# A change to a kernel

A Trainium2 kernel in Tile for eight cores. Each change is traced through the code before it is run; then its result is given, and at the end why.

## The inputs

From the reference program:

~~~python
D_MODEL = 1024
BATCH = 1
SEQ = 256
DEPTH = 2
GRID_W = 64
CTX_LEN = 256
D_CONV = D_MODEL // 4
CONV_K = 3
D_GMLP = D_MODEL // 4
GMLP_GROUPS = 4
GMLP_CHUNK = 128
HEAD_DIM = 64
N_HEADS = D_MODEL // 128
N_KV_HEADS = N_HEADS // 4
Q_PER_KV = N_HEADS // N_KV_HEADS
WINDOW = 128
ATT_BLOCK = 128
ROPE_BASE = 10000.0
N_BRANCH = 3
D_FF_DENSE = ((8 * D_MODEL // 3) + 255) // 256 * 256
N_EXPERTS = 8
TOP_K = 2
D_FF_EXPERT = 7 * D_MODEL // 2
N_DENSE = (DEPTH + 1) // 2
N_MOE = DEPTH // 2
EPS = 1e-6
NEG_INF = -1e30
OFF_CONV = 0
OFF_GMLP = OFF_CONV + 3 * D_CONV
OFF_Q = OFF_GMLP + 2 * D_GMLP
OFF_K = OFF_Q + N_HEADS * HEAD_DIM
OFF_V = OFF_K + N_KV_HEADS * HEAD_DIM
OFF_GATE = OFF_V + N_KV_HEADS * HEAD_DIM
D_IN = OFF_GATE + N_BRANCH * D_MODEL
KV_W = N_KV_HEADS * HEAD_DIM
kernel_name = "hybrid_parallel_conv_gmlp_swa_moe_dit"
_drawn_inputs = setup_float32
def setup_float32(seed: int = 0) -> dict:
    key = jax.random.key(0)
    ks = jax.random.split(key, 24)
    f32 = jnp.float32
    def nrm(k, shape, scale):
        return jax.random.normal(k, shape, f32) * scale
    D = D_MODEL
    return {
        "x": nrm(ks[0], (BATCH, SEQ, D), 1.0),
        "c": nrm(ks[1], (BATCH, D), 1.0),
        "ctx": nrm(ks[2], (BATCH, CTX_LEN, D), 1.0),
        "c_ctx": nrm(ks[3], (D,), 1.0),
        "w_mod": nrm(ks[4], (DEPTH, D, 6 * D), 0.5 * D ** -0.5),
        "b_mod": nrm(ks[5], (DEPTH, 6 * D), 0.01),
        "norm1_g": 1.0 + nrm(ks[6], (DEPTH, D), 0.05),
        "norm2_g": 1.0 + nrm(ks[7], (DEPTH, D), 0.05),
        "w_in": nrm(ks[8], (DEPTH, D, D_IN), D ** -0.5),
        "conv_w": nrm(ks[9], (DEPTH, CONV_K, D_CONV), CONV_K ** -0.5),
        "gmlp_ws": nrm(ks[10], (DEPTH, GMLP_GROUPS, GMLP_CHUNK, GMLP_CHUNK), GMLP_CHUNK ** -0.5),
        "gmlp_b": 1.0 + nrm(ks[11], (DEPTH, GMLP_GROUPS, GMLP_CHUNK), 0.05),
        "attn_sink": nrm(ks[12], (DEPTH, N_HEADS), 0.5),
        "w_br_conv": nrm(ks[13], (DEPTH, D_CONV, D), D_CONV ** -0.5),
        "w_br_gmlp": nrm(ks[14], (DEPTH, D_GMLP, D), D_GMLP ** -0.5),
        "w_br_attn": nrm(ks[15], (DEPTH, N_HEADS * HEAD_DIM, D), (N_HEADS * HEAD_DIM) ** -0.5),
        "w_out": nrm(ks[16], (DEPTH, D, D), D ** -0.5),
        "ffn_w_gu": nrm(ks[17], (N_DENSE, D, 2 * D_FF_DENSE), D ** -0.5),
        "ffn_w_d": nrm(ks[18], (N_DENSE, D_FF_DENSE, D), D_FF_DENSE ** -0.5),
        "moe_router": nrm(ks[19], (N_MOE, D, N_EXPERTS), D ** -0.5),
        "moe_w_gu": nrm(ks[20], (N_MOE, N_EXPERTS, D, 2 * D_FF_EXPERT), D ** -0.5),
        "moe_w_d": nrm(ks[21], (N_MOE, N_EXPERTS, D_FF_EXPERT, D), D_FF_EXPERT ** -0.5),
        "final_norm_g": 1.0 + nrm(ks[22], (D,), 0.05),
    }
def setup_float32(seed=0):
    import zlib
    import numpy as np
    out = dict(_drawn_inputs(seed))
    spreads = {}
    factors = {'ctx': 11.53, 'gmlp_b': 4.459, 'attn_sink': 50.546}
    for name, (base, spread) in spreads.items():
        noise = np.random.default_rng([zlib.crc32(name.encode()), seed]).standard_normal(out[name].shape)
        drawn = base * np.exp(spread * noise) if base else spread * noise
        out[name] = __import__('jax').numpy.asarray(drawn.astype(out[name].dtype))
    for name, factor in factors.items():
        out[name] = (out[name] * factor).astype(out[name].dtype)
    return out
def setup_inputs():
    return {k: jnp.asarray(v).astype(jnp.bfloat16) for k, v in setup_float32(0).items()}
~~~

## The kernel

This version passes the check below. Parts that the changes do not touch are left out, as marked.

~~~python
from contextlib import ExitStack
import numpy as np
from concourse import mybir
import concourse.bass as bass
from concourse.masks import make_identity
ALL = ("core_a", "core_b", "hbm")
BF = mybir.dt.bfloat16
F32 = mybir.dt.float32
U32 = mybir.dt.uint32
I32 = mybir.dt.int32
ALU = mybir.AluOpType
ACT = mybir.ActivationFunctionType
AX = mybir.AxisListType
G = [list(range(8))]
EPS = 1e-6
NE = 4
NEG = -1e30
def input_shard_spec():
    return {
        "w_mod": (None, None, ALL),
        "b_mod": (None, ALL),
        "norm2_g": (None, ALL),
# ... lines 23 to 47 left out
def kernel(tc, ins, outs):
    nc = tc.nc
    with ExitStack() as es:
        _body(nc, tc, ins, outs, es)
def _body(nc, tc, ins, outs, es):
    P = es.enter_context(tc.tile_pool(name="const", bufs=1))
    PS = es.enter_context(tc.psum_pool(name="ps", bufs=1))
    def ptile(shape, dt, name):
        return P.tile(shape, dt, name=name)
    ex = ExitStack()
    E_ = ex.enter_context(tc.tile_pool(name="early", bufs=1))
    W = ex.enter_context(tc.tile_pool(name="work", bufs=2))
    def etile(shape, dt, name):
        return E_.tile(shape, dt, name=name)
    def mm():
        return PS.tile([128, 512], F32, name="mm", tag="mm", bufs=5)
    def tp():
        return PS.tile([128, 1024], BF, name="tp", tag="tp", bufs=2)
    def sm():
        return PS.tile([128, 512], F32, name="sm", tag="sm", bufs=1)
    V, S, T = nc.vector, nc.scalar, nc.tensor
# ... lines 69 to 75 left out
    wmod = [E_.tile([128, 8, 768], BF, name="wmod0", tag="big", bufs=2), None]
# ... lines 77 to 106 left out
    def kc(l, off, w):
        return win[l, :, bass.ds(off, w)].rearrange("(k p) c -> p k c", p=128)
    LW = [{}, {}]
    def pieces(out, l, off, w, step):
        for k in range(0, 8, step):
            nc.sync.dma_start(out=out[:, k:k + step], in_=win[l, k * 128:(k + step) * 128, bass.ds(off, w)].rearrange("(k p) c -> p k c", p=128))
    def load_first(l, step):
# ... lines 114 to 116 left out
        else:
            lb = P.tile([128, 3, 8, 128], BF, name="lb", tag="acts1")
# ... lines 119 to 137 left out
    def load_second(l):
        d = LW[l]
        ga = (etile([128, 8, 384], BF, f"wga{l}") if l == 0 else P.tile([128, 8, 384], BF, name="wga1", tag="acts0"))[:]
        for j in range(3):
            pieces(ga[:, :, j * 128:j * 128 + 128], l, pid * 128 + (2048 + 1024 * j), 128, 2)
        br = etile([128, 8, 128], BF, f"wbrn{l}")
        nc.sync.dma_start(out=br[:, 0:2, :], in_=ins["w_br_conv"][l].rearrange("(k p) c -> p k c", p=128))
# ... lines 145 to 148 left out
        for k in range(0, 8, 2):
            nc.sync.dma_start(out=wo[:, k:k + 2, :], in_=ins["w_out"][l, k * 128:(k + 2) * 128].rearrange("(k p) c -> p k c", p=128))
        d.update(ga=ga, br=br, wo=wo)
    def prep_first(l):
        d = LW[l]
        sv = d["qk"].rearrange("p k (b two i) -> p (k b) two i", two=2, i=16)
        dv = d["rt"].rearrange("p k (b two i) -> p (k b) two i", two=2, i=16)
        V.tensor_copy(dv[:, :, 0, :], sv[:, :, 1, :])
        V.tensor_copy(dv[:, :, 1, :], sv[:, :, 0, :])
        skn = ptile([128, 1], F32, f"skn{l}")
        V.tensor_scalar_mul(skn[:], d["sk"][:], -1.0)
        skp = ptile([128, 1], F32, f"skp{l}")
        V.tensor_copy(skp[:], d["sk"][:])
        cwf = ptile([32, 3], F32, f"cwf{l}")
        V.tensor_copy(cwf[:], d["cw"][:])
        pt = tp()
        T.transpose(pt[:, 0:128], d["gw"][:], ident[:])
        gwt = ptile([128, 128], BF, f"gwt{l}")
        V.tensor_copy(gwt[:], pt[:, 0:128])
        cwd = ptile([32, 3, 32], BF, f"cwd{l}")
        for j in range(3):
            V.tensor_scalar_mul(cwd[:, j, :], ident[0:32, 0:32], cwf[:, j:j + 1])
        d.update(skn=skn, skp=skp, cwd=cwd, gwt=gwt)
    def prep_second(l):
        br = LW[l]["br"]
        wb = (etile if l == 0 else ptile)([128, 8, 128], BF, f"wbr{l}")
        for half in range(2):
            pm = mm()
            for j in range(4):
                a = half * 4 + j
                o = pm[:, j * 128:(j + 1) * 128]
                if a < 4:
                    for c2 in range(2):
                        T.matmul(o[64 * c2:64 * c2 + 64, :], lhsT=i32[:, a % 2, :], rhs=br[:, (a // 2) * 2 + c2, :], start=True, stop=True)
                else:
                    for c4 in range(4):
                        T.matmul(o[32 * c4:32 * c4 + 32, :], lhsT=i64[:, a - 4, :], rhs=br[:, 4 + c4, :], start=True, stop=True, skip_group_check=True)
            S.copy(wb[:, half * 4:half * 4 + 4, :], pm[:].rearrange("p (a c) -> p a c", a=4))
        LW[l]["wb"] = wb
    load_first(0, 8)
    xo = []
    for s in range(2):
        t = etile([128, 2, 128], BF, f"xo{s}")
        nc.sync.dma_start(out=t[:], in_=xsrc[s][:, bass.ds(pid * 128, 128)].rearrange("(t p) d -> p t d", p=128))
        xo.append(t)
    load_second(0)
    bufs = {}
# ... lines 196 to 199 left out
        bufs[n] = phys[b]
    for n in ("m0", "m1", "gst0", "gst1"):
        bufs[n] = phys[n] = ptile([128, 8, 24 if n == "gst0" else 12], F32, n)
    for n in ("st10", "st11", "st20", "st21", "st3", "st4"):
        bufs[n] = phys[n] = ptile([128, 8, 2], F32, n)
    cc = es.enter_context(tc.collective(replica_groups=G, shared_outs=[b[:] for b in phys.values()], sems=len(bufs)))
    sems = dict(zip(bufs, cc.sems))
    def xch(name, src, **kw):
        inc = cc.remote_dma_broadcast_einops(bufs[name][:], src, remote_sem=sems[name], **kw)
        cc.wait_inc(sems[name], inc, acquire=[bufs[name][:]])
        return bufs[name]
    AG = dict(repeat="R p f -> S p R f")
    A2A = dict(rearrange="R p S f -> S p R f")
    def rsqrt(v, n, name, mid=()):
        y = ptile([128, n], F32, f"rstd{name}")
        nc.gpsimd.tensor_tensor(out=y[:], in0=v, in1=nhalf[:, 0:n], op=ALU.pow)
        for f in mid:
            f()
        return y
# ... lines 219 to 234 left out
    ET = mybir.EngineType
    order = es.enter_context(ExitStack())
    order.enter_context(tc.manual_schedule(engines={ET.PE, ET.Activation, ET.DVE, ET.Pool}))
    sil = W.tile([16, 128], F32, name="sil")
# ... lines 239 to 247 left out
    M = [None, None]
    own = [None, None]
    SH = [None, None]
    def ada(l):
        pm = sm()
        for j in range(6):
            for k in range(8):
                T.matmul(pm[:, j * 2:j * 2 + 2], lhsT=wmod[l][:, k, j * 128:(j + 1) * 128], rhs=cTv[:, k, :], start=(k == 0), stop=(k == 7))
        mo = ptile([128, 6, 2], F32, f"mown{l}")
        b = cols[:, 16 + 6 * l:22 + 6 * l]
        for w in range(2):
            V.tensor_add(mo[:, :, w], pm[:, 0:12].rearrange("p (j w) -> p j w", w=2)[:, :, w], b)
        buf = xch(f"m{l}", mo[:].rearrange("p j w -> p (j w)"), **AG)
        M[l] = buf[:].rearrange("p r (j w) -> p (r j) w", w=2)
    def ada_tail(l):
        o = ptile([128, 6, 2], F32, f"own{l}")
        src = M[l].rearrange("p (a d) w -> p a d w", d=8)[:, :, bass.ds(pid, 1), :]
        nc.sync.dma_start(out=o[:].rearrange("p a (o w) -> p a o w", o=1), in_=src)
        own[l] = o
        shb = ptile([128, 2, 8, 2], BF, f"shb{l}")
        for i in range(2):
            V.tensor_copy(shb[:, i], M[l][:, i * 24:i * 24 + 8, :])
        SH[l] = shb
# ... lines 271 to 273 left out
    ssq = W.tile([128, 4], F32, name="ssq")
    junk = E_.tile([128, 2, 1024], BF, name="junk")
# ... lines 276 to 278 left out
    vv = W.tile([128, 4], F32, name="vv")
# ... lines 280 to 287 left out
    def turn(s, hk):
        pt = mm()
        ptv = pt[:].bitcast(BF).rearrange("p (k n) -> p k n", k=4)
        for k in range(4):
            for t in range(2):
                kk = hk * 4 + k
                T.transpose(ptv[:, k, t * 128:(t + 1) * 128], xin[s][:, t, kk * 128:(kk + 1) * 128], ident[:])
        return ptv
    def settle(s, hk, ptv):
        for k in range(4):
            kk = hk * 4 + k
            if hk:
                S.activation(h[s][:, kk, :], ptv[:, k, :], ACT.Identity, scale=a1[:, s, kk:kk + 1], bias=M[0][:, kk, s:s + 1])
            else:
                V.tensor_scalar(h[s][:, kk, :], ptv[:, k, :], a1[:, s, kk:kk + 1], M[0][:, kk, s:s + 1], ALU.mult, ALU.add)
# ... lines 303 to 310 left out
    def proj(ps, wt, hh, n=256, c0=0, c1=128, bias=None):
        for k in range(8):
            T.matmul(ps, lhsT=wt[:, k, c0:c1], rhs=hh[:, k, 0:n], start=(k == 0), stop=(k == 7 and bias is None))
        if bias is not None:
            T.matmul(ps, lhsT=bias[0][:, bias[2] + c0:bias[2] + c1], rhs=bias[1][:], start=False, stop=True)
    kT, vS = {}, {}
    gstat = {}
# ... lines 318 to 333 left out
    def first_shift(s, ps, full, srow, brow):
        pq, pv, pc = ps
        for j in range(2 if s == 0 else 1):
            T.matmul(pq[:, j * 256:(j + 1) * 256], lhsT=brow[:, j * 128:(j + 1) * 128], rhs=srow, start=False, stop=True, skip_group_check=True)
        nv = 96 if full else 64
        for t in range(2):
            T.matmul(pv[:, t * 128:t * 128 + nv], lhsT=srow[:, t * 128:(t + 1) * 128], rhs=brow[:, 256:256 + nv], start=False, stop=True, skip_group_check=True)
        if full:
            T.matmul(pc[:, 0:256], lhsT=brow[:, 352:480], rhs=srow, start=False, stop=True, skip_group_check=True)
    kT, vS, qT, yS, uS, vgS, gstat, gA = {}, {}, {}, {}, {}, {}, {}, {}
    def take_qk(l, s, pq, rb=None):
        nm = f"{l}{s}"
        q = W.tile([64, 256], BF, name="q", tag="q")
        k_ = ptile([64, 256], BF, f"kT{nm}")
        if s == 0:
            tb = tab
            if rb is not None:
                tb = W.tile([128, 2, 256], F32, name="tabr")
                V.tensor_mul(tb[:], tab[:], rb.unsqueeze(1).to_broadcast([128, 2, 256]))
            t1 = W.tile([128, 2, 256], F32, name="t1")
            V.tensor_mul(t1[:], pq[:].rearrange("p (j n) -> p j n", j=2), tb[:])
            V.tensor_add(q[:], t1[0:64, 0, :], t1[0:64, 1, :])
            V.tensor_add(k_[:], t1[64:128, 0, :], t1[64:128, 1, :])
        elif rb is not None:
            V.tensor_mul(k_[:], pq[64:128, 0:256], rb[64:128, :])
        else:
            V.tensor_copy(q[:], pq[0:64, 0:256])
            S.copy(k_[:], pq[64:128, 0:256])
        qT[nm], kT[nm] = q, k_
    def take_v(l, s, pv, full, rs=None):
        nm = f"{l}{s}"
        v = ptile([128, 2, 64], BF, f"v{nm}")
        vg = W.tile([128, 2, 32], F32, name="vg", tag="vg") if l == 0 else ptile([128, 2, 32], F32, "vg1")
        pvv = pv[:].rearrange("p (t c) -> p t c", c=128)
        if rs is None:
            if full:
                S.activation(vg[:], pvv[:, 0:2, 64:96], ACT.Gelu_apprx_tanh)
            V.tensor_copy(v[:], pvv[:, 0:2, 0:64])
        else:
            for t in range(2):
                if full:
                    S.activation(vg[:, t, :], pvv[:, t, 64:96], ACT.Gelu_apprx_tanh, scale=rs[:, t:t + 1])
        vS[nm], vgS[nm] = v, vg
        if full:
            for t in range(2):
                V.bn_stats(gstat[l][:, s * 12 + t * 6:s * 12 + t * 6 + 6], vg[:, t, :])
        if rs is not None:
            for t in range(2):
                S.activation(v[:, t, :], pvv[:, t, 0:64], ACT.Copy, scale=rs[:, t:t + 1])
    CV = {}
    def take_cu(l, s, pc, rb=None, rb2=None):
        nm = f"{l}{s}"
        u = W.tile([64, 256], BF, name="u", tag="u") if rb is None else None
        hs = W.tile([32, 256], F32, name="hs")
        bg = W.tile([32, 256], F32, name="bg")
        ch = W.tile([32, 258], BF, name="ch")
# ... lines 390 to 401 left out
    def take_u(l, s, pc, rb):
        u = W.tile([64, 256], BF, name="u", tag="u")
        ut = W.tile([64, 256], F32, name="ut")
        V.tensor_mul(ut[32:64, :], pc[96:128, 0:256], rb[96:128, :])
        S.activation(u[32:64, :], ut[32:64, :], ACT.Gelu_apprx_tanh)
        uS[f"{l}{s}"] = u
    def branches(l, s):
        nm = f"{l}{s}"
        if nm not in yS:
            yS[nm] = (etile if l == 0 else ptile)([128, 256], BF, f"ys{nm}")
        return yS[nm]
    def conv(l, s):
        nm = f"{l}{s}"
        ch, bg = CV[nm]
        y = branches(l, s)
        pcv = mm()
        for j in range(3):
            T.matmul(pcv[0:32, 0:256], lhsT=LW[l]["cwd"][:, j, :], rhs=ch[:, j:j + 256], start=(j == 0), stop=(j == 2))
        V.tensor_mul(y[0:32, :], bg[:], pcv[0:32, 0:256])
    def gates_mm(l, s, hh, stop=True, parts=((0, 2), (2, 3))):
        pgs = []
        for j0, j1 in parts:
            pg = mm()
            for j in range(j0, j1):
                for k in range(8):
                    T.matmul(pg[:, (j - j0) * 256:(j - j0 + 1) * 256], lhsT=LW[l]["ga"][:, k, j * 128:(j + 1) * 128], rhs=hh[:, k, :], start=(k == 0 and (stop or j == j0)), stop=(stop and k == 7), skip_group_check=not stop)
            pgs.append(pg)
        return pgs
    def warm(n):
        pw = mm()
        for _ in range(n):
            T.matmul(pw[:, 0:256], lhsT=ident[:], rhs=iota[:], start=True, stop=True)
    def gates_shift(pgs, srow, brow):
        for j in range(3):
            T.matmul(pgs[j // 2][:, (j % 2) * 256:(j % 2 + 1) * 256], lhsT=brow[:, j * 128:j * 128 + 128], rhs=srow, start=False, stop=True, skip_group_check=True)
    def gates_act(l, s, pgs, rb=None):
        ga = (etile if l == 0 else ptile)([128, 3, 256], BF, f"ga{l}{s}")
        for (j0, j1), pg in zip(((0, 2), (2, 3)), pgs):
            n = j1 - j0
            src = pg[:, 0:n * 256].rearrange("p (j n) -> p j n", j=n)
            if rb is not None:
                gt = W.tile([128, 2, 256], F32, name="gt")
                V.tensor_mul(gt[:, 0:n, :], src, rb.unsqueeze(1).to_broadcast([128, n, 256]))
                src = gt[:, 0:n, :]
            S.activation(ga[:, j0:j1, :], src, ACT.Tanh, scale=0.5)
        gA[f"{l}{s}"] = ga
    GL = {}
    def gmlp_stats(l, n, mid=()):
        stv = bufs[f"gst{l}"][:].rearrange("p r (t c) -> p t r c", c=6)
        mv = W.tile([128, n, 2], F32, name="mv")
        for t in range(n):
            V.bn_aggr(mv[:, t, :], stv[:, t])
        ve = W.tile([128, n], F32, name="ve")
        V.tensor_scalar_add(ve[:], mv[:, :, 1], EPS)
        GL[l] = mv, rsqrt(ve[:], n, f"G{l}", mid)
    def gmlp_vn(l, s):
        mv, rs = GL[l]
        vn = W.tile([128, 2, 32], BF, name="vn")
        for t in range(2):
            c = s * 2 + t
            V.tensor_scalar(vn[:, t, :], vgS[f"{l}{s}"][:, t, :], mv[:, c, 0:1], rs[:, c:c + 1], ALU.subtract, ALU.mult)
        pg = sm()
        for t in range(2):
            T.matmul(pg[32:64, t * 128:(t + 1) * 128], lhsT=vn[:, t, :], rhs=LW[l]["gwt"][:], start=True, stop=True)
        return pg
    def gmlp_out(l, s, pg):
        nm = f"{l}{s}"
        sp = W.tile([64, 256], F32, name="sp")
        V.tensor_add(sp[32:64, :].rearrange("p (t n) -> p t n", t=2), pg[32:64, 0:256].rearrange("p (t n) -> p t n", t=2), LW[l]["gb"][32:64, :].unsqueeze(1).to_broadcast([32, 2, 128]))
        V.tensor_mul(yS[nm][32:64, :], sp[32:64, :], uS[nm][32:64, :])
    def scores(l, s, n):
        ps = mm()
        qs = qT[f"{l}{s}"][:, n * 128:(n + 1) * 128]
        if s == 0:
            mc = 128 if n == 0 else 0
            T.matmul(ps[:, 0:256], lhsT=qs, rhs=kT[f"{l}0"][:], start=True, stop=False, skip_group_check=True)
            T.matmul(ps[:, mc:mc + 128], lhsT=ident[:], rhs=msk[:, n, :], start=False, stop=True, skip_group_check=True)
            T.matmul(ps[:, 256:512], lhsT=qs, rhs=kT[f"{l}1"][:], start=True, stop=True, skip_group_check=True)
        else:
            T.matmul(ps[:, 0:256], lhsT=qs, rhs=kT[f"{l}1"][:], start=True, stop=True)
        return ps
    def smax_m(l, s, ps):
        w = 512 if s == 0 else 256
        mx = W.tile([128, 1], F32, name="mx", bufs=2)
        V.reduce_max(mx[:], ps[:, 0:w], axis=AX.X)
        nm_ = W.tile([128, 1], F32, name="nm", bufs=2)
        V.tensor_scalar(nm_[:], mx[:], -0.125, LW[l]["skn"][:, 0:1], ALU.mult, ALU.min)
        return ps, nm_, w
    def smax_e(l, x):
        ps, nm_, w = x
        p = W.tile([128, 512], BF, name="p", bufs=2)
        sm_ = W.tile([128, 1], F32, name="sme", bufs=2)
        es_ = W.tile([128, 1], F32, name="es", bufs=2)
        S.activation(es_[:], LW[l]["skp"][:], ACT.Exp, bias=nm_[:, 0:1])
        S.activation(p[:, 0:w], ps[:, 0:w], ACT.Exp, scale=0.125, bias=nm_[:, 0:1], accum_out=sm_[:])
        return p, sm_, es_, w
    def smax_a(l, s, ps):
        return smax_e(l, smax_m(l, s, ps))
    def smax_b(x):
        p, sm_, es_, w = x
        V.tensor_add(sm_[:], sm_[:], es_[:])
        iv = W.tile([128, 1], F32, name="iv", bufs=2)
        V.reciprocal(iv[:], sm_[:])
        pb = W.tile([128, 512], BF, name="pb", bufs=2)
        V.tensor_scalar_mul(pb[:, 0:w], p[:, 0:w], iv[:, 0:1])
        pt = tp()
        for j in range(w // 128):
            T.transpose(pt[:, j * 128:(j + 1) * 128], pb[:, j * 128:(j + 1) * 128], ident[:])
        return pt, w
    def av_a(x):
        pt, w = x
        pT = W.tile([128, 512], BF, name="pT", bufs=2)
        V.tensor_copy(pT[:, 0:w], pt[:, 0:w])
        return pT, w
    def av_b(l, s, n, x):
        pT, w = x
        nk = w // 128
        po = mm()
        vs = ([vS[f"{l}0"][:, 0, :], vS[f"{l}0"][:, 1, :]] if s == 0 else []) + [vS[f"{l}1"][:, 0, :], vS[f"{l}1"][:, 1, :]]
        for j in range(nk):
            T.matmul(po[64:128, 0:128], lhsT=vs[j], rhs=pT[:, j * 128:(j + 1) * 128], start=(j == 0), stop=(j == nk - 1))
        S.copy(branches(l, s)[64:128, n * 128:(n + 1) * 128], po[64:128, 0:128])
    def send_y(l, s):
        return xch(f"y{l}{s}", yS[f"{l}{s}"][:], repeat="R (a b) f -> S (R b) a f", sizes={"a": 8})
    def mixed(l, s):
        nm = f"{l}{s}"
        ya, ga = bufs["y" + nm], gA[nm]
        mix = P.tile([128, 256], BF, name="mx" + nm, tag=f"mx{s}")
        t = []
        for j, (a0, a1_) in enumerate(((0, 2), (2, 4), (4, 8))):
            pb = mm()
            for a in range(a0, a1_):
                T.matmul(pb[:, 0:256], lhsT=LW[l]["wb"][:, a, :], rhs=ya[:, a, :], start=(a == a0), stop=(a == a1_ - 1))
            m_ = W.tile([128, 256], F32, name=f"mg{j}")
            V.scalar_tensor_tensor(m_[:], ga[:, j, :], 1.0, pb[:, 0:256], ALU.add, ALU.mult)
            t.append(m_)
        V.tensor_add(t[0][:], t[0][:], t[1][:])
        V.tensor_add(mix[:], t[0][:], t[2][:])
        return xch(f"mix{nm}", mix[:], **AG)
    def wout(l, s):
        ma = bufs[f"mix{l}{s}"]
        po = mm()
        for k in range(8):
            T.matmul(po[:, 0:256], lhsT=LW[l]["wo"][:, k, :], rhs=ma[:, k, :], start=(k == 0), stop=(k == 7))
        return po
    def send_norm(x, a, tag, s):
        xt = P.tile([128, 256], BF, name=f"xs{tag}{s}", tag=f"xs{s or 0}", bufs=2)
        V.tensor_scalar_mul(xt[:], x[:], a)
        xch(f"xt{tag}{s}", xt[:], **AG)
        sq = W.tile([128, 256], BF, name="sq")
        S.activation(sq[:], x[:], ACT.Square)
        ps = sm()
        for t in range(2):
            T.matmul(ps[:, t:t + 1], lhsT=sq[:, t * 128:(t + 1) * 128], rhs=ones[:], start=True, stop=True)
        so = ptile([128, 2], F32, f"so{tag}{s}")
        V.tensor_copy(so[:], ps[:, 0:2])
        xch(f"st{tag}{s}", so[:], **AG)
    def recv_rstd(tag, s, mid=()):
        st = bufs[f"st{tag}{s}"]
        v = W.tile([128, 2], F32, name="v2")
        V.tensor_reduce(v[:], st[:].rearrange("p r t -> p t r"), axis=AX.X, op=ALU.add)
        V.tensor_scalar(v[:], v[:], 1.0 / 1024, EPS, ALU.mult, ALU.add)
        return rsqrt(v[:], 2, f"N{tag}{s}", mid), v
    def norm_a(tag, s, mid=()):
        rs, v = recv_rstd(tag, s, mid)
        sv = W.tile([128, 2, 2], BF, name="sv", bufs=2)
        V.memset(sv[:], 0.0)
        V.tensor_mul(sv[:, :, s], v[:], rs[:])
        dgs = []
        for t in range(2):
            dg = W.tile([128, 128], F32, name="dg", bufs=4)
            V.tensor_scalar_mul(dg[:], identf[:], rs[:, t:t + 1])
            dgs.append(dg)
        return rs, sv, dgs
    def norm_b(x, own_bufs=None):
        rs, sv, dgs = x
        pr = tp()
        for t in range(2):
            T.transpose(pr[0:2, t * 128:(t + 1) * 128], sv[:, t, :], ident[:])
        if own_bufs is None:
            srow, rb = W.tile([2, 256], BF, name="srow", bufs=2)[:], W.tile([128, 256], F32, name="rb", bufs=2)[:]
        else:
            rb, srow = own_bufs
        S.copy(srow, pr[0:2, 0:256])
        pb = sm()
        for t in range(2):
            T.matmul(pb[:, t * 128:(t + 1) * 128], lhsT=onesf[:], rhs=dgs[t][:], start=True, stop=True)
        S.copy(rb, pb[:, 0:256])
        return rs, rb, srow
    def brows(l, i, parts, name):
        w = sum(c for _, c in parts)
        out = (etile if l == 0 else ptile)([2, w], BF, name)
        o = 0
        for wt, c in parts:
            for c0 in range(0, c, 384):
                n = min(384, c - c0)
                pm = mm()
                for k in range(8):
                    T.matmul(pm[0:2, 0:n], lhsT=SH[l][:, i, k, :], rhs=wt[:, k, c0:c0 + n], start=(k == 0), stop=(k == 7))
                S.copy(out[:, o:o + n], pm[0:2, 0:n])
                o += n
        return out
    def gain(l, par, s, grow, name):
        a = ptile([128, 1], F32, name)
        V.scalar_tensor_tensor(a[:], own[l][:, par, s:s + 1], 1.0, cols[:, grow:grow + 1], ALU.add, ALU.mult)
        return a
    def halfgate(l, par, s, name, f=0.5):
        a = ptile([128, 1], F32, name)
        V.tensor_scalar_mul(a[:], own[l][:, par, s:s + 1], f)
        return a
    wgu = E_.tile([128, 8, 704], BF, name="wgu", tag="big", bufs=2)
    gsrc = ins["ffn_w_gu"][0]
    for j in range(2):
        for k in range(8):
            nc.sync.dma_start(out=wgu[:, k, j * 352:(j + 1) * 352], in_=gsrc[k * 128:(k + 1) * 128, bass.ds(pid * 352 + 2816 * j, 352)])
    wfd = etile([128, 3, 1024], BF, "wfd")
    dsrc = ins["ffn_w_d"][0]
    for k in range(3):
        n = 128 if k < 2 else 96
        for j in range(2):
            nc.sync.dma_start(out=wfd[0:n, k, j * 512:(j + 1) * 512], in_=dsrc[k * 128:k * 128 + n, j * 512:(j + 1) * 512])
    wmod[1] = E_.tile([128, 8, 768], BF, name="wmod1", tag="big", bufs=2)
    for k in range(8):
        for j in range(2):
            nc.sync.dma_start(out=wmod[1][:, k, j * 384:(j + 1) * 384], in_=ins["w_mod"][1, k * 128:(k + 1) * 128, j * 384:(j + 1) * 384])
    load_first(1, 4)
    load_second(1)
    rtr = ptile([128, 8, 8], BF, "rtr")
    nc.sync.dma_start(out=rtr[:], in_=ins["moe_router"][0].rearrange("(k p) e -> p k e", p=128))
    x1, x2 = [None, None], [None, None]
    gstat[0] = ptile([128, 24], F32, "gs0")
    f1 = first(0, 1, h[1], True)
    take_qk(0, 1, f1[0])
    take_v(0, 1, f1[1], True)
    f0 = first(0, 0, h[0], True)
    take_v(0, 0, f0[1], True)
    xch("gst0", gstat[0][:], **AG)
    take_cu(0, 1, f1[2])
    take_cu(0, 0, f0[2])
    take_qk(0, 0, f0[0])
    sc = [scores(0, 1, n) for n in range(2)]
    pg1 = gates_mm(0, 1, h[1])
    sa = [smax_a(0, 1, p) for p in sc]
    gmlp_stats(0, 4)
    conv(0, 1)
    conv(0, 0)
    sc0 = [scores(0, 0, n) for n in range(2)]
    sb = [smax_b(x) for x in sa]
    pg = gmlp_vn(0, 1)
    at = [av_a(x) for x in sb]
    for n in range(2):
        av_b(0, 1, n, at[n])
    gmlp_out(0, 1, pg)
    send_y(0, 1)
    sm0 = [smax_m(0, 0, sc0[n]) for n in range(2)]
    sa = [smax_e(0, x) for x in sm0]
    gates_act(0, 1, pg1)
    pg0 = gates_mm(0, 0, h[0], True, ((0, 2),))
    prep_second(0)
    mixed(0, 1)
    sb = [smax_b(x) for x in sa]
    pg = gmlp_vn(0, 0)
    at = [av_a(x) for x in sb]
    for n in range(2):
        av_b(0, 0, n, at[n])
    gmlp_out(0, 0, pg)
    send_y(0, 0)
    pg0 += gates_mm(0, 0, h[0], True, ((2, 3),))
    gates_act(0, 0, pg0)
    pt = tp()
    T.transpose(pt[:, 0:128], rows2[:], ident[:])
    V.tensor_copy(cols[:, 36:40], pt[:, 0:4])
    for s in (1, 0):
        pt = tp()
        for t in range(2):
            T.transpose(pt[:, t * 128:(t + 1) * 128], xo[s][:, t, :], ident[:])
        S.copy(x0T[s][:], pt[:, 0:256])
    FC = ((0, 128), (128, 256), (256, 352))
    def ffn_mm(s, i, stop=False):
        xt = bufs[f"xt1{s}"]
        f0, f1 = FC[i]
        pg = mm()
        for j in range(2):
            for k in range(8):
                T.matmul(pg[0:f1 - f0, j * 256:(j + 1) * 256], lhsT=wgu[:, k, 352 * j + f0:352 * j + f1], rhs=xt[:, k, :], start=(k == 0 and j == 0), stop=False, skip_group_check=True)
        return pg
    def ffn_act(s, i, pg, nrm, act):
        f0, f1 = FC[i]
        n = f1 - f0
        for j in range(2):
            T.matmul(pg[0:n, j * 256:(j + 1) * 256], lhsT=bf0[j][:, f0:f1], rhs=nrm[2], start=False, stop=True, skip_group_check=True)
        gu = W.tile([128, 2, 256], F32, name="gu")
        V.tensor_mul(gu[0:n], pg[0:n, :].rearrange("p (j n) -> p j n", j=2), nrm[1][0:n, :].unsqueeze(1).to_broadcast([n, 2, 256]))
        sg = W.tile([128, 256], F32, name="sg")
        S.activation(sg[0:n, :], gu[0:n, 0, :], ACT.Silu)
        V.tensor_mul(act[0:n, i, :], sg[0:n, :], gu[0:n, 1, :])
    def ffn_down(s, act):
        part = E_.tile([128, 8, 256], BF, name="part", bufs=2)
        for dd in range(4):
            pd = mm()
            for j in range(2):
                d = dd * 2 + j
                for i, (f0, f1) in enumerate(FC):
                    n = f1 - f0
                    T.matmul(pd[:, j * 256:(j + 1) * 256], lhsT=wfd[0:n, i, d * 128:(d + 1) * 128], rhs=act[0:n, i, :], start=(i == 0), stop=(i == 2))
            if dd % 2:
                V.tensor_copy(part[:, dd * 2:dd * 2 + 2, :], pd[:].rearrange("p (j n) -> p j n", j=2))
            else:
                S.copy(part[:, dd * 2:dd * 2 + 2, :], pd[:].rearrange("p (j n) -> p j n", j=2))
        xch(f"red{s}", part[:], **A2A)
    def res2(s):
        rd = bufs[f"red{s}"]
        pr = mm()
        for k in range(8):
            T.matmul(pr[:, 0:256], lhsT=ident[:], rhs=rd[:, k, :], start=(k == 0), stop=(k == 7))
        x2[s] = P.tile([128, 256], F32, name=f"x2{s}", tag="xr", bufs=4)
        V.scalar_tensor_tensor(x2[s][:], pr[:, 0:256], own[0][:, 5, s:s + 1], x1[s][:], ALU.mult, ALU.add)
        send_norm(x2[s], g2[s][:, 0:1], 2, s)
    def res1(s):
        po = wout(0, s)
        x1[s] = P.tile([128, 256], F32, name=f"x1{s}", tag="xr", bufs=4)
        V.scalar_tensor_tensor(x1[s][:], po[:, 0:256], hg[s][:, 0:1], x0T[s][:], ALU.mult, ALU.add)
        send_norm(x1[s], g1[s][:, 0:1], 1, s)
    hg = [halfgate(0, 2, s, f"hg0{s}") for s in range(2)]
    g1 = [gain(0, 4, s, 37, f"ga20{s}") for s in range(2)]
    res1(1)
    mixed(0, 0)
    bf0 = [brows(0, 1, [(wgu[:, :, j * 352:(j + 1) * 352], 352)], f"bf0{j}") for j in range(2)]
    res1(0)
    act1, act0 = W.tile([128, 3, 256], BF, name="act"), W.tile([128, 3, 256], BF, name="act")
    warm(12)
    p0 = ffn_mm(1, 0)
    na1 = norm_a(1, 1)
    na0 = norm_a(1, 0)
    p1 = ffn_mm(1, 1)
    n1 = norm_b(na1)
    ffn_act(1, 0, p0, n1, act1)
    ada(1)
    p2 = ffn_mm(1, 2)
    ffn_act(1, 1, p1, n1, act1)
    q0 = ffn_mm(0, 0)
    ffn_act(1, 2, p2, n1, act1)
    n0 = norm_b(na0)
    q1 = ffn_mm(0, 1)
    ffn_act(0, 0, q0, n0, act0)
    q2 = ffn_mm(0, 2)
    ffn_act(0, 1, q1, n0, act0)
    ffn_act(0, 2, q2, n0, act0)
    ffn_down(1, act1)
    ada_tail(1)
    g2 = [gain(1, 1, s, 36, f"ga11{s}") for s in range(2)]
    ffn_down(0, act0)
    prep_first(1)
    d1 = LW[1]
    res2(1)
    b1 = brows(1, 0, [(d1["qk"], 128), (d1["rt"], 128), (d1["vv"][:], 96), (d1["cu"], 128)], "b1")
    res2(0)
    prep_second(1)
    shx = E_.tile([128, 8, 128], BF, name="shx", bufs=1)
    V.tensor_copy(shx[:], SH[1][:, 1, :, 0:1].to_broadcast([128, 8, 128]))
    plb = sm()
    for k in range(8):
        T.matmul(plb[:, 0:8], lhsT=shx[:, k, :], rhs=rtr[:, k, :], start=(k == 0), stop=(k == 7))
    lgb = ptile([128, 8], F32, "lgb")
    S.copy(lgb[:], plb[:, 0:8])
    hot = ptile([128, 1], F32, "hot")
    S.activation(hot[:], ones[:], ACT.Gelu_apprx_tanh)
    hx = bufs["xt20"]
    gstat[1] = ptile([128, 12], F32, "gs1")
    keep = [(phys["bcB"][:, i:i + 2, :].rearrange("p a n -> p (a n)").bitcast(F32), phys["bcB"][0:2, i + 2, :]) for i in (0, 3)]
    nac = norm_a(2, 1)
    na = norm_a(2, 0)
    f0 = first(1, 0, hx, True, True)
    nx1 = norm_b(na, keep[0])
    first_shift(0, f0, True, nx1[2], b1)
    take_v(1, 0, f0[1], True, nx1[0])
    xch("gst1", gstat[1][:], **AG)
    nc1 = norm_b(nac, keep[1])
    b1g = brows(1, 0, [(d1["ga"], 384)], "b1g")
    ex.close()
    WB = es.enter_context(tc.tile_pool(name="wexpB", bufs=1, reuse_waits="tile"))
    wl = ExitStack()
    W = wl.enter_context(tc.tile_pool(name="workL", bufs=1, reuse_waits="tile"))
    quart = pid % 4
    WT = {}
    def load_gu(i, lo, hi, step):
        n = (hi - lo) * 128
        w_ = WB.tile([128, 8, 2, n], BF, name="we", tag=f"we{n}", bufs={256: 7, 384: 3}[n])
        src = ins["moe_w_gu"][0, i]
        for k in range(0, 8, step):
            for j in range(2):
                nc.sync.dma_start(out=w_[:, k:k + step, j, :], in_=src[k * 128:(k + step) * 128, bass.ds(quart * 896 + (j * 3584 + lo * 128), n)].rearrange("(k p) c -> p k c", p=128))
        for f in range(lo, hi):
            WT["g", i, f] = w_, (f - lo) * 128
    def load_d(i, step):
        w_ = WB.tile([128, 7, 1024], BF, name="wd", tag="wd", bufs=2)
        src = ins["moe_w_d"][0, i]
        for k in range(0, 7, step):
            n = min(step, 7 - k)
            if step == 1:
                for j in range(2):
                    nc.sync.dma_start(out=w_[:, k, j * 512:(j + 1) * 512], in_=src[k * 128:(k + 1) * 128, j * 512:(j + 1) * 512])
            else:
                nc.sync.dma_start(out=w_[:, k:k + n, :], in_=src[k * 128:(k + n) * 128, :].rearrange("(k p) c -> p k c", p=128))
        WT["d", i] = w_
    PARTS = ((0, 2), (2, 4), (4, 7))
    for i in range(2):
        for a, b in PARTS:
            load_gu(i, a, b, 2 if i == 0 and b - a == 2 else 1)
        if i == 0:
            load_d(i, 1)
    hg1 = halfgate(1, 2, 0, "hg1")
    g3 = gain(1, 4, 0, 38, "ga21")
    rb2 = W.tile([128, 256], F32, name="rb2")
    f1 = first(1, 1, bufs["xt21"], False, True)
    first_shift(1, f1, False, nc1[2], b1)
    take_u(1, 0, f0[2], nx1[1])
    take_qk(1, 0, f0[0], nx1[1])
    take_qk(1, 1, f1[0], nc1[1])
    pg0 = gates_mm(1, 0, hx, False, ((0, 2),))
    S.activation(rb2[:], nx1[1], ACT.Square)
    S.activation(hot[:], ones[:], ACT.Exp)
    sc0 = [scores(1, 0, n) for n in range(2)]
    take_v(1, 1, f1[1], False, nc1[0])
    sm0 = []
    gmlp_stats(1, 2, [lambda n=n: sm0.append(smax_m(1, 0, sc0[n])) for n in range(2)])
    sa = [smax_e(1, x) for x in sm0]
    pg = gmlp_vn(1, 0)
    sb = [smax_b(sa[0])]
    pg0 += gates_mm(1, 0, hx, False, ((2, 3),))
    sb.append(smax_b(sa[1]))
    at = [av_a(sb[0])]
    av_b(1, 0, 0, at[0])
    take_cu(1, 0, f0[2], nx1[1], rb2)
    at.append(av_a(sb[1]))
    conv(1, 0)
    av_b(1, 0, 1, at[1])
    gmlp_out(1, 0, pg)
    gates_shift(pg0, nx1[2], b1g)
    warm(8)
    send_y(1, 0)
    gates_act(1, 0, pg0, nx1[1])
    mixed(1, 0)
    warm(12)
    po = wout(1, 0)
    x3 = P.tile([128, 256], F32, name="x3", tag="xr", bufs=4)
    V.scalar_tensor_tensor(x3[:], po[:, 0:256], hg1[:, 0:1], x2[0][:], ALU.mult, ALU.add)
    def send3(x, a, tag):
        send_norm(x, a, tag, "")
    send3(x3, g3[:, 0:1], 3)
    after = ptile([1, 2], F32, "after")
    nc.sync.dma_start(out=after[:], in_=x3[0:1, 0:2])
    load_d(1, 1)
    for i in range(2, NE):
        for a, b in PARTS[0:3 if i < 3 else 1]:
            load_gu(i, a, b, 4)
    banks = [mm() for _ in range(5)]
    for i, b in enumerate(banks):
        if i % 2:
            S.mul(b[:].rearrange("p (j n) -> p j n", j=2), iota[:].unsqueeze(1).to_broadcast([128, 2, 256]), 0.0)
        else:
            V.memset(b[:], 0.0)
    order.close()
    wl.close()
    W = es.enter_context(tc.tile_pool(name="workM", bufs=1, reuse_waits="tile"))
    def ltile(shape, dt, name, tag=None):
        return W.tile(shape, dt, name=name, tag=tag or name)
    xt3 = bufs["xt3"]
    lg = W.tile([128, 2, 8], F32, name="lg")
    pl = sm()
    for t in range(2):
        for k in range(8):
            T.matmul(pl[:, t * 8:(t + 1) * 8], lhsT=xt3[:, k, t * 128:(t + 1) * 128], rhs=rtr[:, k, :], start=(k == 0), stop=(k == 7))
    htok = ltile([128, 2, 1024], BF, "htok", "hB")
    pts = []
    for t in range(2):
        pt = tp()
        for k in range(8):
            T.transpose(pt[:, k * 128:(k + 1) * 128], xt3[:, k, t * 128:(t + 1) * 128], ident[:])
        pts.append(pt)
    rs3 = recv_rstd(3, "")[0]
    for t in range(2):
        V.scalar_tensor_tensor(lg[:, t, :], pl[:, t * 8:(t + 1) * 8], rs3[:, t:t + 1], lgb[:], ALU.mult, ALU.add)
        S.activation(htok[:, t, :], pts[t][:], ACT.Copy, scale=rs3[:, t:t + 1])
    top = W.tile([128, 2, 8], F32, name="top")
    ix = W.tile([128, 2, 8], U32, name="ix")
    for t in range(2):
        V.max(out=top[:, t, :], in_=lg[:, t, :])
        V.max_index(out=ix[:, t, :], in_max=top[:, t, :], in_values=lg[:, t, :])
    eq = W.tile([128, 2, 2, NE], F32, name="eq")
    V.tensor_tensor(out=eq[:], in0=ix[:, :, 0:2].rearrange("p t c -> p c t").unsqueeze(3).to_broadcast([128, 2, 2, NE]), in1=me[:].unsqueeze(1).unsqueeze(1).to_broadcast([128, 2, 2, NE]), op=ALU.is_equal)
    maskb = W.tile([128, 2, NE], BF, name="maskb")
    V.tensor_add(maskb[:], eq[:, 0], eq[:, 1])
    pp = sm()
    n1, n2, n3 = NE, 2 * NE, 3 * NE
    T.matmul(pp[:, n2:n3], lhsT=onesb[:], rhs=maskb[:, 0, :], start=True, stop=False, skip_group_check=True)
    T.matmul(pp[:, n2:n3], lhsT=onesb[:], rhs=maskb[:, 1, :], start=False, stop=True, skip_group_check=True)
    T.matmul(pp[:, 0:n1], lhsT=tri[:], rhs=maskb[:, 0, :], start=True, stop=True, skip_group_check=True)
    T.matmul(pp[:, n1:n2], lhsT=tri[:], rhs=maskb[:, 1, :], start=True, stop=False, skip_group_check=True)
    T.matmul(pp[:, n1:n2], lhsT=onesb[:], rhs=maskb[:, 0, :], start=False, stop=True, skip_group_check=True)
    off = W.tile([128, 2, NE], F32, name="off")
    V.tensor_scalar(off[:], maskb[:], -512.0, 512.0, ALU.mult, ALU.add)
    cnt = W.tile([1, 2 * NE], I32, name="cnt")
    V.tensor_scalar_max(cnt[:, 0:NE], pp[0:1, n2:n3], 1.0)
    pos = W.tile([128, 2, NE], F32, name="pos")
    V.tensor_add(pos[:], off[:], pp[:, 0:n2].rearrange("p (t i) -> p t i", t=2))
    sr = [T.shape_register(4 + i) for i in range(2 * NE)]
    def counts(lo):
        _, nv_ = nc.values_load_multi_w_load_instructions(cnt[0:1, lo:lo + NE], engines=(mybir.EngineType.PE,), min_val=1, max_val=256, skip_runtime_bounds_check_because="a sum of 256 zeros and ones, at least 1")
        T.move_shape(sr[lo:lo + NE], [[(1, n)] for n in nv_])
    counts(0)
    def dmm(out, lhsT, rhs, r, **kw):
        return T.matmul(out.shape_from_register(sr[r]), lhsT=lhsT, rhs=rhs.shape_from_register(sr[r]), **kw)
    se = [None] * NE
    def select(i, eng):
        se[i] = ltile([128, 2, 256], BF, f"se{i}", f"se{i % 2}")
        for t in range(2):
            eng.tensor_scalar(se[i][:, t, :], iota[:], pos[:, t, i:i + 1], None, ALU.is_equal)
    df = W.tile([128, 2], F32, name="df")
    th = W.tile([128, 2], F32, name="th")
    gate = W.tile([128, 2, NE], F32, name="gate")
    def gates():
        V.tensor_sub(df[:], top[:, :, 0], top[:, :, 1])
        S.activation(th[:], df[:], ACT.Tanh, scale=0.5)
        V.tensor_sub(gate[:], eq[:, 0], eq[:, 1])
        for t in range(2):
            V.scalar_tensor_tensor(gate[:, t, :], gate[:, t, :], th[:, t:t + 1], maskb[:, t, :], ALU.mult, ALU.add)
        V.tensor_scalar_mul(gate[:], gate[:], 0.5)
        c2 = W.tile([1, NE], F32, name="c2")
        V.tensor_scalar(c2[:], pp[0:1, n2:n3], 128.5, 255.0, ALU.is_ge, ALU.mult)
        V.tensor_scalar_add(cnt[:, NE:2 * NE], c2[:], 1.0)
    nb = [0]
    def bank():
        nb[0] += 1
        return banks[nb[0] % 5]
    def ev(o, i, n):
        if n % 2:
            S.copy(o, i)
        else:
            V.tensor_copy(o, i)
    hold = [None, None, phys["bcA"], phys["bcB"]]
    def gather(i):
        h_ = hold[i] if i > 1 else ltile([128, 8, 256], BF, f"hg{i}", f"hg{i}")
        for kk in range(4):
            ph = bank()
            for k in range(2):
                for t in range(2):
                    d = (kk * 2 + k) * 128
                    dmm(ph[:, k * 256:(k + 1) * 256], htok[:, t, d:d + 128], se[i][:, t, :], i, start=(t == 0), stop=(t == 1))
            if kk % 2:
                for k in range(2):
                    S.activation(h_[:, kk * 2 + k, :], ph[:, k * 256:(k + 1) * 256], ACT.Identity, bias=M[1][:, 24 + kk * 2 + k, 0:1])
            else:
                V.tensor_add(h_[:, kk * 2:kk * 2 + 2, :], ph[:].rearrange("p (k n) -> p k n", k=2), M[1][:, 24 + kk * 2:26 + kk * 2, 0:1].to_broadcast([128, 2, 256]))
        return h_
    def gated(i):
        g_ = W.tile([128, 2, 256], BF, name="selg")
        for t in range(2):
            V.tensor_scalar(g_[:, t, :], iota[:], pos[:, t, i:i + 1], gate[:, t, i:i + 1], ALU.is_equal, ALU.mult)
        pt = tp()
        for st in range(2):
            for t in range(2):
                T.transpose(pt[:, st * 256 + t * 128:st * 256 + (t + 1) * 128], g_[:, t, st * 128:(st + 1) * 128], ident[:])
        x = ltile([128, 2, 256], BF, f"gT{i}")
        V.tensor_copy(x[:], pt[:, 0:512].rearrange("p (s n) -> p s n", s=2))
        return x
    pair = [None, None]
    def up(i, fs):
        if pair[i // 2] is None:
            pair[i // 2] = P.tile([128, 2, 7, 256], BF, name=f"ac{i}", tag=f"acts{i // 2}")
        a_ = pair[i // 2][:, i % 2]
        for f in fs:
            w_, c = WT["g", i, f]
            pg = bank()
            for j in range(2):
                for k in range(8):
                    dmm(pg[:, j * 256:(j + 1) * 256], w_[:, k, j, c:c + 128], hg[i][:, k, :], i, start=(k == 0), stop=(k == 7))
            sg = W.tile([128, 256], BF, name="sgm", bufs=2)
            S.activation(sg[:], pg[:, 0:256], ACT.Silu)
            V.tensor_mul(a_[:, f, :], sg[:], pg[:, 256:512])
    def down(i):
        a_ = pair[i // 2][:, i % 2]
        yT = phys["bxB"] if i == 3 else ltile([128, 8, 256], BF, f"yT{i}", ("hA", "hB", "hB")[i])
        for dd in range(4):
            pd = bank()
            for j in range(2):
                d = (dd * 2 + j) * 128
                for f in range(7):
                    dmm(pd[:, j * 256:(j + 1) * 256], WT["d", i][:, f, d:d + 128], a_[:, f, :], i, start=(f == 0), stop=(f == 6))
            ev(yT[:, dd * 2:dd * 2 + 2, :], pd[:].rearrange("p (k n) -> p k n", k=2), dd)
        return yT
    def turned(i, yT):
        y_ = hold[i][:].rearrange("p k n -> p (k n)").rearrange("p (s d) -> p s d", s=2) if i > 1 else ltile([128, 2, 1024], BF, f"ye{i}", f"hg{i}")[:]
        for st in range(2):
            pt = tp()
            for k in range(8):
                T.transpose(pt[:, k * 128:(k + 1) * 128], yT[:, k, st * 128:(st + 1) * 128], ident[:])
            ev(y_[:, st, :], pt[:], st)
        return y_
    def scatter(ii, out, add=None):
        for dd in range(4):
            pd = bank()
            for j in range(2):
                d = (dd * 2 + j) * 128
                o_ = pd[:, j * 256:(j + 1) * 256]
                for i in ii:
                    T.matmul(o_, lhsT=ye[i][:, 0, d:d + 128], rhs=gT[i][:, 0, :], start=(i == ii[0]), stop=False, skip_group_check=True)
                for i in ii:
                    dmm(o_, ye[i][:, 1, d:d + 128], gT[i][:, 1, :], NE + i, start=False, stop=(i == ii[-1]), skip_group_check=True)
            src = pd[:].rearrange("p (j n) -> p j n", j=2)
            o = out[:, dd * 2:dd * 2 + 2, :]
            if add is None:
                ev(o, src, dd)
            else:
                V.tensor_add(o, src, add[:, dd * 2:dd * 2 + 2, :])
    hg = [None] * NE
    gT, yTs, ye = [None] * NE, [None] * NE, [None] * NE
    select(0, V)
    select(1, V)
    gates()
    hg[0] = gather(0)
    up(0, range(2))
    load_gu(3, *PARTS[1], 4)
    select(2, V)
# ... lines 1026 to 1052 left out
    for dd in range(4):
        pd = bank()
        for j in range(2):
            d = (dd * 2 + j) * 128
            o_ = pd[:, j * 256:(j + 1) * 256]
            T.matmul(o_, lhsT=ye[2][:, 0, d:d + 128], rhs=gT[2][:, 0, :], start=True, stop=False, skip_group_check=True)
            dmm(o_, ye[2][:, 1, d:d + 128], gT[2][:, 1, :], NE + 2, start=False, stop=True, skip_group_check=True)
        V.tensor_add(early2[:, dd * 2:dd * 2 + 2, :], pd[:].rearrange("p (j n) -> p j n", j=2), early[:, dd * 2:dd * 2 + 2, :])
    ye[3] = turned(3, yTs[3])
# ... lines 1062 to 1067 left out
    x4 = P.tile([128, 256], F32, name="x4", tag="xr", bufs=4)
# ... lines 1069 to 1082 left out
~~~

## The check

Each version is built for the chip and then run in the instruction-level simulator with its race detector on. The run must end, and the outputs must be finite and agree with the reference within bounds. A version can fail by a data race, a semaphore race, a deadlock, NaN or inf, wrong values, a read of memory that it has not written, or a refusal by the build. The simulator fills memory that was never written with NaN and refuses most reads of bytes that still belong to an earlier tile. Tile gives a tile its slot at its first write; tiles of one tag take their slots in the order in which the code first writes them, while other ready work may be reordered; a deadlock over slots is found when the kernel is built.

## Change 1, to the kernel above

~~~diff
--- before.py
+++ after.py
@@ -657,17 +657,20 @@
     sa = [smax_e(0, x) for x in sm0]
     gates_act(0, 1, pg1)
     pg0 = gates_mm(0, 0, h[0], True, ((0, 2),))
-    prep_second(0)
-    mixed(0, 1)
     sb = [smax_b(x) for x in sa]
     pg = gmlp_vn(0, 0)
     at = [av_a(x) for x in sb]
+    prep_second(0)
     for n in range(2):
         av_b(0, 0, n, at[n])
     gmlp_out(0, 0, pg)
     send_y(0, 0)
     pg0 += gates_mm(0, 0, h[0], True, ((2, 3),))
+    mixed(0, 1)
     gates_act(0, 0, pg0)
+    bf0 = [brows(0, 1, [(wgu[:, :, j * 352:(j + 1) * 352], 352)], f"bf0{j}") for j in range(1)]
+    mixed(0, 0)
+    bf0.append(brows(0, 1, [(wgu[:, :, 352:704], 352)], "bf01"))
     pt = tp()
     T.transpose(pt[:, 0:128], rows2[:], ident[:])
     V.tensor_copy(cols[:, 36:40], pt[:, 0:4])
@@ -725,8 +728,6 @@
     hg = [halfgate(0, 2, s, f"hg0{s}") for s in range(2)]
     g1 = [gain(0, 4, s, 37, f"ga20{s}") for s in range(2)]
     res1(1)
-    mixed(0, 0)
-    bf0 = [brows(0, 1, [(wgu[:, :, j * 352:(j + 1) * 352], 352)], f"bf0{j}") for j in range(2)]
     res1(0)
     act1, act0 = W.tile([128, 3, 256], BF, name="act"), W.tile([128, 3, 256], BF, name="act")
     warm(12)
@@ -754,8 +755,8 @@
     prep_first(1)
     d1 = LW[1]
     res2(1)
+    res2(0)
     b1 = brows(1, 0, [(d1["qk"], 128), (d1["rt"], 128), (d1["vv"][:], 96), (d1["cu"], 128)], "b1")
-    res2(0)
     prep_second(1)
     shx = E_.tile([128, 8, 128], BF, name="shx", bufs=1)
     V.tensor_copy(shx[:], SH[1][:, 1, :, 0:1].to_broadcast([128, 8, 128]))
@@ -777,7 +778,6 @@
     take_v(1, 0, f0[1], True, nx1[0])
     xch("gst1", gstat[1][:], **AG)
     nc1 = norm_b(nac, keep[1])
-    b1g = brows(1, 0, [(d1["ga"], 384)], "b1g")
     ex.close()
     WB = es.enter_context(tc.tile_pool(name="wexpB", bufs=1, reuse_waits="tile"))
     wl = ExitStack()
@@ -818,11 +818,12 @@
     take_u(1, 0, f0[2], nx1[1])
     take_qk(1, 0, f0[0], nx1[1])
     take_qk(1, 1, f1[0], nc1[1])
-    pg0 = gates_mm(1, 0, hx, False, ((0, 2),))
+    take_v(1, 1, f1[1], False, nc1[0])
     S.activation(rb2[:], nx1[1], ACT.Square)
     S.activation(hot[:], ones[:], ACT.Exp)
     sc0 = [scores(1, 0, n) for n in range(2)]
-    take_v(1, 1, f1[1], False, nc1[0])
+    pg0 = gates_mm(1, 0, hx, False, ((0, 2),))
+    b1g = brows(1, 0, [(d1["ga"], 384)], "b1g")
     sm0 = []
     gmlp_stats(1, 2, [lambda n=n: sm0.append(smax_m(1, 0, sc0[n])) for n in range(2)])
     sa = [smax_e(1, x) for x in sm0]
~~~

### Trace

1. Hunks in order.
   - Layer 0 tail: `prep_second(0)` moves below `av_a`. `mixed(0, 1)` moves below `send_y(0, 0)` and the (2,3) gate matmuls. `bf0` is built in two calls, with `mixed(0, 0)` between them. Touches tags `mm`, `sm`, `tp`, `mg0..2`, `mx0`, `mx1`; buffers `y00`, `y01`, `mix01`, `mix00`; `wgu`, `SH[0]`.
   - The old `mixed(0, 0)` and `bf0` lines after `res1(1)` go.
   - `res2(0)` moves above `b1`.
   - `b1g` leaves its place before `ex.close()`.
   - `take_v(1, 1)` moves up, `pg0` moves below `scores`, and `b1g` follows.

2. Do definitions precede uses in layer 0? `mixed(0, 1)` reads `LW[0]["wb"]` (written by `prep_second(0)`, still earlier), `gA["01"]` (`gates_act(0, 1, pg1)`, earlier) and `y01` (sent earlier). `mixed(0, 0)` reads `gA["00"]`, and `gates_act(0, 0, pg0)` stands above it. `y00` has been sent. All written.

3. Do the `mm` slots (5) suffice? After `smax_e` and `gates_act(0, 1)`, the scores and `pg1` are dead.
   - `pg0` first part: 1 live. `prep_second`: two more, each drained by `S.copy`. `av_b`: two, each drained.
   - `pg0` second part: 2 live. `mixed(0, 1)`: three `pb`, peak 5, each drained by a DVE `scalar_tensor_tensor` that needs only `ga01` and its own bank.
   - `gates_act(0, 0)` then frees both.
   Would strict rotation put `pg0`'s second part on the first's slot (n and n+5)? The old order had `mixed`'s third bank at n+5 of the same live tile, and slots come from a free pool, so a live bank is merely passed over. No cycle arises.

4. `sm` has one slot: `pg = gmlp_vn(0, 0)` holds it until `gmlp_out`. `prep_second` and `av_b` between them use only `mm`. `tp` has two: both `smax_b` tiles are released by `av_a`, before `prep_second`.

5. `bf0` early: is `wgu` there? Its DMAs are coded well above, in the second `big` slot; only `wmod1` waits for `wmod0`, whose reader `ada(0)` is not after this point. `SH[0]` comes from an `ada_tail(0)` call inside left-out lines, and no line is left out between the new and old places of `bf0`, so it precedes both. Names `bf00` and `bf01` persist; indexing `bf0[j]` still finds two tiles.

6. Cross-core: `mix00` is now sent before any wait that a reader of `mix01` needs, and `y00` before `mixed(0, 1)`. Could `mix00` land on bytes a peer still reads as `y01`? The map `bufs[n] = phys[b]` is left out. Printed uses (`keep` in `bcB` while `xt21` is live, `bcA`/`bcB` freed for `hold`, `bxB` for `yT`) fit separate context and x pairs, but do not prove it. Under such pairs `mix00` meets no `y01`. Within the x stream, `xt10` follows `mix00` from all, `red0` follows `xt10` from all: unchanged chain.

7. Exchange deadlock? Every core runs the same order, and each send's source depends only on earlier instructions; semaphores stay per name. None found.

8. `res2(0)` before `b1`: `x2` tag `xr` has four slots for x11, x10, x21, x20. `send_norm` uses `sm` and `xs0`, drained in turn. `b1` reads `qk`, `rt`, `SH[1]`, untouched by `res2`.

9. `b1g` after `ex.close()`: does it read closed memory? For l=1 `brows` writes a `ptile`, and reads `SH[1]` (`ptile`) and `d1["ga"]` (`P.tile` tag `acts0`, not retaken until `up(0)`). It uses no `W` or `E_` tile. `gates_shift(pg0, nx1[2], b1g)` comes later, so the name exists.

10. Layer 1 slots: after `take_qk` and `take_v(1, 1)`, only the bank of `f0[2]` remains for `take_cu`. Scores make 3, `pg0` 4, `brows` 5, drained at once by `S.copy`. That is exactly full. `pg0`'s open accumulation sits in its own bank, and `first_mm` clears only its own bank, as the Trainium skill's PSUM page states. `smax_e` then frees the scores. `first` is partly left out, but `f0[1]` and `f1` are all consumed above.

11. `take_v(1, 1)` needs `nc1[0]` and `f1[1]` after `first_shift`; both precede.

12. Weighing: the riskiest access is `mix00` arriving early, resting on the unseen map; printed buffer names point to disjoint streams. Slots close at peak 5. The forecast is a pass.

Verdict before the run: it passes the check (chance of passing: 85 in 100).

### Result

The version passed the check.

## Why change 1 passed

A near version deadlocked:

~~~text
concourse.bass_interp.DeadlockException: Deadlock detected!
Tile mm_1753 (needed by I-1754, InstMatmult from kernel.py::600) is waiting for a slot of tag 'mm' (without tag= or offset=, a tile's tag is its name) of pool 'ps' (bufs=5); all of that tag's slots are held by mm_1495, mm_1682, mm_1727, mm_1731, mm_1735.
Tile we_2151 (needed by I-2152, InstDMACopy from kernel.py::793) is waiting for a slot of tag 'we256' of pool 'wexpB' (bufs=7); all of that tag's slots are held by we_1575, we_1584, we_1625, we_1642, we_1956, we_1961, we_1971.
[cut]
~~~

From that version to this one:

~~~diff
--- before.py
+++ after.py
@@ -819,4 +819,5 @@
     take_qk(1, 0, f0[0], nx1[1])
     take_qk(1, 1, f1[0], nc1[1])
+    take_v(1, 1, f1[1], False, nc1[0])
     S.activation(rb2[:], nx1[1], ACT.Square)
     S.activation(hot[:], ones[:], ACT.Exp)
@@ -824,5 +825,4 @@
     pg0 = gates_mm(1, 0, hx, False, ((0, 2),))
     b1g = brows(1, 0, [(d1["ga"], 384)], "b1g")
-    take_v(1, 1, f1[1], False, nc1[0])
     sm0 = []
     gmlp_stats(1, 2, [lambda n=n: sm0.append(smax_m(1, 0, sc0[n])) for n in range(2)])
~~~

The tight place is the five `mm` banks in layer 1, where `b1g` now takes a bank among the attention scores. When `brows` asks, the holders are `f0[2]` (kept for `take_cu`), the two `scores` banks and the first part of `pg0`: four, so the single 384-column bank of `b1g` is the fifth. That holds because `take_v(1, 1, f1[1], False, nc1[0])` now stands before `scores` and its `S.activation` calls release `f1[1]`.

In the near version that call came after `b1g`. `f1[1]` was then a fifth holder, and `brows` needed a sixth bank: the message shows `mm_1753` waiting while `mm_1495`, `mm_1682`, `mm_1727`, `mm_1731` and `mm_1735` hold all five. Likely these are `f0[2]`, `f1[1]`, the two scores and `pg0`, in that order of ids.

The reader that would free `f1[1]` sat behind `S.copy(out[:, o:o + n], pm[0:2, 0:n])` of the same `brows` on the Activation queue, and that copy waits for the matmuls that want the bank. `manual_schedule` names Activation and PE; that it keeps their written order is read from its name and the deadlock. The rule itself, five slots with none free, comes from the message and `bufs=5`. The waiting `we_2151` is likely a consequence downstream.

On a chip. No chip run of this version is shown, and a pass in the simulator leaves that open.

The trace in hindsight. The forecast was right. Step 10 decided it: its count of `f0[2]`, two scores, `pg0` and `brows` gives 5, and recounts to 5. It rests on `first`, no line of whose definition is printed; the unpacking `pq, pv, pc = ps` and the message's five holders bear it out. Step 10 is wrong in one remark that does not change its count: it calls `first` partly left out, but its definition is left out whole. Step 10 did not say that moving `take_v(1, 1)` up is what keeps the count from reaching 6. Step 5's source of `SH[0]` and step 6's map `bufs[n] = phys[b]` rested on left-out lines; the pass settles both for the simulator run.

To carry over. When a matmul group that takes a PSUM bank is moved among tiles still live, count the holders of its tag at that point, and check that the instruction freeing the tightest one is not queued behind the new group's own evacuation on the same engine.
